# A change to a kernel

A Trainium2 kernel in raw Bass. Each change is traced through the code before it is run; then its result is given, and at the end why.

## The inputs

From the reference program:

~~~python
D_MODEL = 1024
BATCH = 1
SEQ = 512
DEPTH = 2
GRID_W = 64
CTX_LEN = 256
N_MIXERS = 4
HEAD_DIM = 64
ATTN_SCALE = HEAD_DIM ** -0.5
ROPE_THETA = 10000.0
NORM_EPS = 1e-6
Q_BLOCK = 128
N_MOD = 6
DA_HEADS = D_MODEL // (2 * HEAD_DIM)
NA_HEADS = D_MODEL // HEAD_DIM
NA_ROWS_MAX = 8
NA_COLS = 16
LRU_WIDTH = D_MODEL
LRU_BLOCK = 256
LRU_BLOCKS = LRU_WIDTH // LRU_BLOCK
LRU_CONV = 4
LRU_C = 8.0
GQA_Q_HEADS = D_MODEL // HEAD_DIM
GQA_KV_HEADS = GQA_Q_HEADS // 4
D_FF = 4 * D_MODEL
N_META = 16
BLOCK = 128
WINDOW = 128
RET_HEADS = 8
RET_QK_DIM = D_MODEL // 16
RET_V_DIM = D_MODEL // 8
ATT_Q_HEADS = 8
ATT_KV_HEADS = 2
ATT_GROUP = ATT_Q_HEADS // ATT_KV_HEADS
ATT_HEAD_DIM = D_MODEL // 16
ROPE_DIM = ATT_HEAD_DIM // 4
ROPE_THETA_2 = 500000.0
XPOS_THETA = 10000.0
D_FF_2 = 4 * D_MODEL
EPS = 1e-6
NEG_INF = -1e30
RET_QK = RET_HEADS * RET_QK_DIM
RET_V = RET_HEADS * RET_V_DIM
ATT_Q = ATT_Q_HEADS * ATT_HEAD_DIM
ATT_KV = ATT_KV_HEADS * ATT_HEAD_DIM
def setup_inputs(seed=0):
    out = dict(first_inputs(seed))
    for name, value in second_inputs(seed + 1).items():
        if name != "x":
            out[name + "_2"] = value
    return out
def setup_inputs(seed=0):
    import zlib
    import numpy as np
    out = dict(_drawn_inputs(seed))
    spreads = {}
    factors = {'norm1_g': 7.991,
     'a_q_norm_g': 8.0,
     'a_k_norm_g': 8.0,
     'a_lambda_q1': 4.96,
     'a_lambda_k1': 7.683,
     'a_lambda_q2': 4.882,
     'a_lambda_k2': 6.884,
     'a_subln_g': 3.7,
     'b_q_norm_g': 8.0,
     'b_k_norm_g': 8.0,
     'b_rpb': 23.563,
     'norm_mix_post_2': 7.536,
     'norm_ff_pre_2': 2.99,
     'norm_ff_post_2': 9.009,
     'attn_sink_2': 8.0}
    for name, (base, spread) in spreads.items():
        noise = np.random.default_rng([zlib.crc32(name.encode()), seed]).standard_normal(out[name].shape)
        drawn = base * np.exp(spread * noise) if base else spread * noise
        out[name] = jnp.asarray(drawn.astype(out[name].dtype))
    for name, factor in factors.items():
        out[name] = (out[name] * factor).astype(out[name].dtype)
    return out
~~~

## The kernel

This version passes the check below. Parts that the changes do not touch are left out, as marked.

~~~python
import itertools
from contextlib import ExitStack
import numpy as np
import concourse.bass as bass
from concourse import mybir
F32 = mybir.dt.float32
F32R = mybir.dt.float32r
ALU = mybir.AluOpType
ACT = mybir.ActivationFunctionType
AX = mybir.AxisListType.X
P = 128
D = 1024
KT = D // P
N_LAT, N_CTX, N_META = 512, 256, 16
N_ALL = N_LAT + N_CTX
N_HYB = N_META + N_LAT
# ... lines 17 to 22 left out
REL_W = N_LAT + N_HYB
# ... lines 24 to 35 left out
        self.spans, self.n, self.tiles = spans, spans[-1][1], []
        for s, (lo, hi) in enumerate(spans):
# ... lines 38 to 45 left out
    def then_inc(self, sem, value):
        return self
    def wait_ge(self, sem, value):
        return self
# ... lines 50 to 58 left out
    def tick(self, sem, *events, by=1):
        if sem not in self.sems:
            self.sems[sem] = self.new("s_" + sem)
        self.count[sem] = self.count.get(sem, 0) + by
        here = (self.sems[sem], self.count[sem])
        self.newest[sem.split("_")[0]] = here
        for event in events:
            self.place[event] = here
        return self.sems[sem], by
    def at(self, *event):
        return self.place.get(event, (None, 0))
# ... lines 70 to 75 left out
    def wait_ge(self, sem, value):
        if value > self.passed.get(id(sem), 0):
            self.passed[id(sem)] = value
            self.engine.wait_ge(sem, value)
# ... lines 80 to 160 left out
def program(nc, t):
    stack = ExitStack()
    with stack:
# ... lines 164 to 184 left out
        X = sb("residual", [P, KT, N_META + N_ALL], F32, o_x)
        SCR = sb("scratch", [P, 6, N_ALL], F32, o_scr)
# ... lines 187 to 220 left out
        HYB = N_HYB * 4
# ... lines 222 to 227 left out
        HID = [sb(f"hidden_{n}", [P, KT, N_ALL], F32R, o_r + i * HB) for i, n in enumerate(("hi", "lo"))]
# ... lines 229 to 233 left out
        WT = con("weights_T", N_ALL)
        RBC = WT[:, 0:N_HYB]
# ... lines 236 to 250 left out
        DEC = [sb(f"decay{i}", [P, REL_W], F32, o_z + 4 * HYB + 10240 + i * REL_W * 4) for i in range(3)]
# ... lines 252 to 278 left out
        tick, at, note = signals.tick, signals.at, signals.note
        OTHERS = ("pe", "act", "dve", "pool")
        ALL, LAT, HALVES = Tokens((0, N_LAT), (N_LAT, N_ALL)), Tokens((0, N_LAT)), Tokens((0, 256), (256, N_LAT))
        HYBRID, LATE = (Tokens((a, N_META + 256), (N_META + 256, N_HYB)) for a in (0, N_META))
# ... lines 283 to 323 left out
        def norm_tokens(norm):
            name, layer = norm
            if name in ("mix", "ff", "post"):
                return kept(layer)
            return HYBRID if name not in ("n1", "n2") else HALVES if norm == ("n2", 1) else ALL
# ... lines 329 to 342 left out
        def x_hyb(k):
            return X[:, k, 0:N_HYB]
# ... lines 345 to 369 left out
        def view_of(*job):
            return BANK[bank_of[job]]
        def tensor_program(e):
# ... lines 373 to 388 left out
            def close(*job):
                idle.append(bank_of[job])
# ... lines 391 to 478 left out
            def broadcast(norm, span):
                a = norm_tokens(norm).spans[span][0]
                view = take("bc", norm, span)
                e.wait_ge(*at("ri", norm, span))
                for i, lo, n in norm_tokens(norm).rows(span):
                    m = e.matmul(view[:, lo - a:lo - a + n], spread(RI[0:n, i:i + 1], P), ident[0:n, 0:n],
                                 start=True, stop=True)
                m.then_inc(*tick("pe_row", ("bc", norm, span)))
# ... lines 487 to 773 left out
            def rotate(job, x, perm, copied, tok):
                e.wait_ge(*copied)
                e.wait_ge(*at("tables"))
                for span, (lo, hi) in enumerate(tok.spans):
# ... lines 778 to 780 left out
                    close(*job, span)
            def hybrid_layer(layer):
                w_in, tok, units = f"w_in{layer}", kept(layer), WINDOW[layer]
                ready = normed(("pre", layer))
                starts = [lo for lo, _ in ROW_TILES]
                def ret_project(g):
                    b = g % 2
                    for kind in range(2 if g else 0):
                        yield from product_T(("rqk", layer, g, kind), (w_in, 4 * kind + g), U_HI, U_LO, HYBRID, ready)
                    weights = wide_weights(((w_in, 8 + 2 * g), (w_in, 9 + 2 * g)))
                    for part in range(3):
                        yield from product_N(("rv", layer, g, part), weights, U_HI, U_LO,
                                             starts[2 * part:2 * part + 2], ready, part == 2)
                        if part == 0:
                            for kind, dst in ((0, RQ), (1, RK)):
# ... lines 796 to 807 stand in the diff
                    b = g % 2
                    lo, hi = tok.spans[span]
                    for kind in range(2):
                        e.wait_ge(*at("rr", layer, g, kind))
                    for j, (k0, nk) in enumerate(ROW_TILES):
# ... lines 813 to 818 left out
                        for s in range(2):
                            close("rs", layer, g, span, j, s)
                def ret_values(g, span):
                    lo, hi = tok.spans[span]
                    e.wait_ge(*at("rvd", layer, g, 2))
                    for s in range(2):
# ... lines 825 to 827 left out
                        for j, (k0, nk) in enumerate(ROW_TILES):
# ... lines 829 to 831 left out
                        close(*job)
                def ret_statistics(g, span):
                    a = tok.spans[span][0]
                    view = take("rst", layer, g, span)
                    for s in range(2):
                        e.wait_ge(*at("rsq", layer, g, span, s))
                        for t_, (_, lo, n) in enumerate(tok.rows(span)):
# ... lines 839 to 841 left out
                    close("rst", layer, g, span)
                def ret_broadcast(g, span):
                    a = tok.spans[span][0]
                    e.wait_ge(*at("rvp", layer, g, span))
                    for s in range(2):
                        job = ("rb", layer, g, span, s)
                        view = take(*job)
                        for t_, (_, lo, n) in enumerate(tok.rows(span)):
# ... lines 850 to 853 left out
                        close(*job)
                def ret_units(g, fill):
                    ret_scores(g, 0)
# ... lines 857 to 862 stand in the diff
                    ret_statistics(g, 0)
                    fill()
                    ret_broadcast(g, 0)
# ... lines 866 to 874 left out
                for g in range(4):
                    fill = Fill(6, 2 * product_cost(HYBRID) + sum(cost_N(5)) + 1.0, ret_project(g + 1)) if g < 3 else \
# ... lines 877 to 881 left out
                def win_project(*tiles):
                    for i in tiles:
                        x, of = (AQ[:, i, :], tok) if i < 4 else (AK, HYBRID)
                        yield from product_T(("win", layer, i), (w_in, 24 + i), U_HI, U_LO, of, ready)
                        rotate(("wrot", layer, i), x, perm_rope, at("wx", layer, i), of)
                        projected.add(i)
                        yield 1.0
                run(win_project(0, 4))
                run(product_T(("wv", layer), (w_in, 29), U_HI, U_LO, HYBRID, ready))
                e.wait_ge(*at("wvx", layer))
                for part, tiles in enumerate((ROW_TILES[0:4], ROW_TILES[4:5])):
# ... lines 893 to 980 left out
        def scalar_program(e):
# ... lines 982 to 988 left out
            def split_up_to(i):
                while split_to[0] <= i and split_to[0] < len(order):
                    n = split_to[0]
                    split_to[0] += 1
                    if order[n][1]:
# ... lines 994 to 998 left out
                        e.activation(whi[s % N_SPLIT][:, 0:kt, :], raw[n % N_RAW][:, 0:kt, :], ACT.Copy).then_inc(
# ... lines 1000 to 1014 left out
            def square(norm, k, span, x, *done):
                lo, hi = norm_tokens(norm).spans[span]
                before = norm_before[norm]
                over = (span,) if norm_tokens(before) is norm_tokens(norm) else (0, 1)
                e.wait_ge(*at(*done, span))
                if k == 0:
                    for s in over:
                        e.wait_ge(*at("stat", before, s))
                    to = SCR[:, 5, lo:hi]
                else:
                    if k == 1:
                        for s in over:
                            e.wait_ge(*at("stat", before, s))
                    e.wait_ge(*at("sum", norm, k - 1 - (norm[0] != "ff"), span))
                    to = SCR[:, square_row(norm, k), lo:hi]
                e.activation(to, x[:, lo:hi], ACT.Square).then_inc(*tick("act_norm", ("sq", norm, k, span)))
            def high(norm, k, span, hhi):
                lo, hi = norm_tokens(norm).spans[span]
                if norm[0] in ("ff", "pre"):
                    e.wait_ge(*(at("xm", 1, 3, k, span) if norm == ("pre", 0) else at("px", norm_before[norm], k, span)))
# ... lines 1035 to 1057 left out
            def first_norm():
# ... lines 1059 to 1068 left out
                e.activation(SMALL[:, 2:4], SMALL[:, 0:2], ACT.Exp).then_inc(*tick("act_begin", ("lam3",)))
                e.activation(LOGD[:, :], vec("decay", 0, 32), ACT.Exp).then_inc(*tick("act_begin", ("decay",)))
                def high(k):
# ... lines 1072 to 1074 left out
                    m.then_inc(*tick("act_norm", ("hh", norm, k, 0), ("hh", norm, k, 1)))
                for k in range(KT):
# ... lines 1077 to 1079 left out
                    e.activation(FIRST_ROWS[k % 2], view_of("mod0", k)[:, 0:2 * P], ACT.Copy).then_inc(
# ... lines 1081 to 1086 left out
            def modulation(layer, m_from, m_to):
                for m0 in range(m_from, m_to, 2):
# ... lines 1089 to 1093 left out
                    e.activation(ROWS, view_of("mod", layer, m0)[:, 0:2 * P], ACT.Copy).then_inc(
                        *tick("act_mod", ("rows", layer, m0)))
                    yield 0.2
            def project_heads(layer, g, w):
# ... lines 1098 to 1120 left out
                for part in range(3):
# ... lines 1122 to 1130 left out
                    e.activation(V[b][:, 2 * part:2 * part + 2, :], tiles, ACT.Copy).then_inc(
# ... lines 1132 to 1136 left out
            def diff_units(g, fill, tail):
# ... lines 1138 to 1142 left out
                def expo(i):
                    e.wait_ge(*at("max", 0, g, i))
                    e.wait_ge(*(at("w", 0, g, i - 1) if i else at("w", 0, g - 1, 11)))
                    if DIFF[i][1] < 4:
# ... lines 1147 to 1155 left out
                        m.then_inc(*tick("act_attn", ("exp", 0, g, i), ("free", *job)))
# ... lines 1157 to 1162 left out
                def turn_weights(i):
                    e.wait_ge(*(at("o", 0, g, i - 1) if i else at("o", 0, g - 1, 11)))
                    for part, (a, c) in enumerate(ALL.spans):
                        if a >= first_key(DIFF[i][1]):
                            job = ("t", 0, g, i, part)
                            e.wait_ge(*at(*job))
                            e.activation(WT[:, a:c], view_of(*job)[:, 0:c - a], ACT.Copy).then_inc(
# ... lines 1170 to 1186 left out
            def near_units(g, fill, tail):
                def expo(i):
                    for s in range(2):
                        x = NS[i % 2][s]
                        e.wait_ge(*at("max", 1, g, i, s))
                        e.activation(x, x, ACT.Exp, bias=small(i, s), accum_out=small(i, 2 + s)).then_inc(
                            *tick("act_attn", ("w", 1, g, i, s)))
                def turn_weights(i):
                    e.wait_ge(*(at("o", 1, g, i - 1) if i else at("o", 1, g - 1, 7)))
                    for s in range(2):
                        job = ("t", 1, g, i, s)
                        e.wait_ge(*at(*job))
                        e.activation(NWT[s], view_of(*job), ACT.Copy).then_inc(
                            *tick("act_attn", ("wt", 1, g, i, s), ("free", *job)))
                def turn_out(i):
# ... lines 1202 to 1204 left out
                    e.activation(OT[:, k, 0:N_LAT].rearrange("p (r c) -> p c r", c=GRID_W)[:, 16 * qt:16 * qt + 16, :],
                                 view_of("o", 1, g, i)[:, 0:P].rearrange("p (c r) -> p c r", r=8), ACT.Copy).then_inc(
# ... lines 1207 to 1210 left out
            def attention_layer(layer, side):
# ... lines 1212 to 1214 left out
                def head_split(k):
                    e.wait_ge(*at("projected", layer, 3, "pe"))
                    e.wait_ge(*at("head", layer, k))
                    e.activation(H_HI[:, k, 0:tok.n], OT[:, k, 0:tok.n], ACT.Copy).then_inc(
# ... lines 1219 to 1237 left out
            def mlp(name, hid, tok, ends, w1, w2, finish, side=()):
                side = iter(side)
                a, n = tok.spans[0][0], tok.n
                for q in range(4):
                    for m in range(KT):
# ... lines 1243 to 1245 left out
                        for span, (lo, hi) in enumerate((ends if first else tok).spans):
# ... lines 1247 to 1250 left out
                            e.activation(SCR[:, j, lo:hi], view_of(*job)[:, 0:hi - lo], ACT.Relu).then_inc(
# ... lines 1252 to 1254 left out
                        e.activation(hid[0][:, m, a:n], SCR[:, 2 + j, a:n], ACT.Copy).then_inc(
# ... lines 1256 to 1265 left out
            def diffusion_layer(layer, side1, side2):
                attention_layer(layer, side1)
                def finish(q, m, span):
                    if q == 3 and layer == 0:
                        square(("n1", 1), m, span, x_all(m, N_ALL), "xm", layer, q, m)
# ... lines 1271 to 1276 left out
            def last_tile(m, span):
                square(("pre", 0), m, span, x_hyb(m), "xm", 1, 3, m)
                high(("pre", 0), m, span, U_HI)
            def hybrid_layer(layer):
# ... lines 1281 to 1290 stand in the diff
                        def evacuate(span, lo, hi):
                            job = ("rqk", layer, g, kind, span)
                            e.wait_ge(*at("prod", *job))
                            for other in OTHERS:
                                e.wait_ge(*at("rets", layer, g - 2, other))
                            e.activation(dst[:, b, lo:hi], view_of(*job)[:, 0:hi - lo], ACT.Copy, scale=sc).then_inc(
                                *tick("act_proj", ("rx", layer, g, kind), ("free", *job)))
# ... lines 1298 to 1315 stand in the diff
                        for span, (lo, hi) in enumerate(tok.spans):
                            e.wait_ge(*at("rgt", layer, m_, span))
                            e.activation(TMP[:, 2 + m_ % 2, lo:hi], TMP[:, m_ % 2, lo:hi], ACT.Sigmoid).then_inc(
                                *tick("act_proj", ("rsig", layer, m_, span)))
                    yield from later(product_T((w_in, 16 + m_), tok), 2, behind)
                    behind.append(sigmoid)
                def decay_strip(h):
                    e.wait_ge(*at("dlog", layer, h))
                    e.activation(DEC[h % 4][:, :], DEC[h % 4][:, :], ACT.Exp).then_inc(
                        *tick("act_attn", ("dec", layer, h)))
                def ret_out(g, span):
                    lo, hi = tok.spans[span]
                    for s in range(2):
                        job = ("ro", layer, g, span, s)
                        e.wait_ge(*at(*job))
                        e.activation(OR[:, 2 * g + s, lo:hi], view_of(*job)[:, 0:hi - lo], ACT.Copy).then_inc(
                            *tick("act_attn", ("ror", layer, g, span, s)))
                        e.wait_ge(*at("rst", *ret_before(layer, g, span)))
                        e.activation(RSQ[:, s, 0:hi - lo], view_of(*job)[:, 0:hi - lo], ACT.Square).then_inc(
                            *tick("act_attn", ("rsq", layer, g, span, s), ("free", *job)))
                def ret_units(g, fill):
                    for span in range(2):
# ... lines 1338 to 1343 stand in the diff
                    note("act", "rets", layer, g, "act")
                split_up_to(number[w_in, 9])
                decay_strip(0)
                decay_strip(1)
                run(ret_project(0))
                for g in range(4):
                    fill = Fill(6, 2 * product_cost(HYBRID) + sum(cost_N(5)) + 1.0, ret_project(g + 1)) if g < 3 else \
                        Fill(6, 4 * product_cost(tok), *(gate_retention(m_) for m_ in range(4)))
                    ret_units(g, fill)
                    fill.rest()
# ... lines 1354 to 1356 left out
                def win_project(*tiles):
                    for i in tiles:
                        x, of = (AQ[:, i, :], tok) if i < 4 else (AK, HYBRID)
                        def evacuate(span, lo, hi):
                            job = ("win", layer, i, span)
                            e.wait_ge(*at("prod", *job))
                            e.activation(x[:, lo:hi], view_of(*job)[:, 0:hi - lo], ACT.Copy, scale=SCALE).then_inc(
                                *tick("act_proj", ("wx", layer, i), ("free", *job)))
                        yield from product_T((w_in, 24 + i), of, evacuate if i < 4 else None)
                        projected.add(i)
                        yield 1.0
                run(win_project(0, 4))
                run(product_T((w_in, 29), HYBRID))
                e.wait_ge(*at("wvt", layer, 0))
                e.activation(AV[:, 0:4, :], view_of("wvt", layer, 0).rearrange("p (j c) -> p j c", c=P),
                             ACT.Copy).then_inc(*tick("act_proj", ("free", "wvt", layer, 0)))
                e.wait_ge(*at("wvt", layer, 1))
                e.activation(AV[0:N_META, 4, :], view_of("wvt", layer, 1)[0:N_META, 0:P], ACT.Copy).then_inc(
# ... lines 1375 to 1381 left out
                def expo(i):
                    _, nq, ts, _ = geometry(units[i][1])
                    for s in range(2):
                        x = WS[i % 2][s][0:nq, 0:17 + P * len(ts)]
                        e.wait_ge(*at("max", 2, layer, i, s))
                        e.activation(x, x, ACT.Exp, bias=w_small(i, s, nq), accum_out=w_small(i, 2 + s, nq)).then_inc(
                            *tick("act_attn", ("w", 2, layer, i, s)))
                def turn_weights(i):
# ... lines 1390 to 1392 left out
                    for s in range(2):
# ... lines 1394 to 1397 left out
                        e.activation(to[0:N_META, 384:384 + nq], view[0:N_META, 384:384 + nq], ACT.Copy).then_inc(
                            *tick("act_attn", ("wt", 2, layer, i, s), ("free", "t", 2, layer, i, s)))
                def turn_out(i):
# ... lines 1401 to 1403 left out
                    e.activation(OA[:, pr, q0:q0 + nq], view_of("o", 2, layer, i)[:, 0:nq], ACT.Copy).then_inc(
# ... lines 1405 to 1410 left out
                for m_ in range(KT):
                    e.activation(OR_HI[:, m_, first:], OR[:, m_, first:], ACT.Copy).then_inc(*tick("act_split", ("rh", layer, m_)))
                for m_ in range(4):
                    e.activation(OA_HI[:, m_, first:], OA[:, m_, first:], ACT.Copy).then_inc(*tick("act_split", ("ah", layer, m_)))
# ... lines 1415 to 1425 left out
                for k in range(KT):
                    e.activation(U_HI[:, k, first:], OR[:, k, first:], ACT.Copy).then_inc(*tick("act_split", ("xh", layer, k)))
                w_mo, w1 = f"w_mix_o{layer}", f"w_ff1_{layer}"
                def mixed(m_, span):
# ... lines 1430 to 1432 left out
                    e.activation(MO[:, m_, lo:hi], view_of(*job)[:, 0:hi - lo], ACT.Copy).then_inc(
# ... lines 1434 to 1443 left out
                def finish(q, m, span):
                    lo, hi = tok.spans[span]
                    if q == 0:
                        job = ("w2", ("ffn", layer), q, m, span)
                        e.wait_ge(*at("prod", *job))
                        e.activation(OR[:, m, lo:hi], view_of(*job)[:, 0:hi - lo], ACT.Copy).then_inc(
# ... lines 1450 to 1484 left out
        def vector_program(e):
# ... lines 1486 to 1516 left out
            def mean_square(norm, span):
# ... lines 1518 to 1531 left out
                m.then_inc(*tick("dve_norm", ("rs", norm, span), ("free", "stat", norm, span)))
            def rows_for_retention(layer):
                for span in range(2):
                    mean_square(("pre", layer), span)
                e.wait_ge(*at("rs", ("pre", layer), 1))
                e.tensor_scalar(RE[:, 0:5], RS[:, 0:5], EPS, None, ALU.mult)
                e.reciprocal(R2[:, 0:5], RS[:, 0:5]).then_inc(*tick("dve_norm", ("r2", layer)))
                e.wait_ge(*at("r2", layer))
            def guard(layer):
                norm, m = ("ff", layer), None
                tiles = [row for span in range(2) for row in norm_tokens(norm).rows(span)]
                for span in range(2):
                    e.wait_ge(*at("stat", norm, span))
                    e.wait_ge(*at("rs", ("post", layer - 1), span))
# ... lines 1546 to 1548 left out
                    m.then_inc(*tick("dve_norm", ("re", layer), ("free", "stat", norm, span)))
# ... lines 1550 to 1553 left out
                m.then_inc(*tick("dve_norm", ("guard", layer)))
            def normalise(norm, span):
# ... lines 1556 to 1558 left out
                def low(k):
                    e.wait_ge(*at("hh", norm, k, span))
                    e.scalar_tensor_tensor(
                        out=H_LO[:, k, lo:hi], in0=SCR[:, k % 2, lo:hi],
                        scalar=mod(layer, 0 if name == "n1" else 3, k, s), in1=H_HI[:, k, lo:hi].bitcast(F32),
                        op0=ALU.add, op1=ALU.subtract).then_inc(*tick("dve_norm", ("hl", norm, k, span)))
                e.wait_ge(*at("bc", norm, span))
                for k in range(KT):
                    if k > 1:
                        e.wait_ge(*at("hl", norm, k - 2, span))
                    e.scalar_tensor_tensor(
                        out=SCR[:, k % 2, lo:hi], in0=x_all(k, hi)[:, lo:hi], scalar=GS[:, 2 * k + s:2 * k + s + 1],
                        in1=view_of("bc", norm, span)[:, 0:hi - lo], op0=ALU.mult, op1=ALU.mult).then_inc(
                        *tick("dve_norm", ("nt", norm, k, span), ("free", "bc", norm, span)))
# ... lines 1573 to 1576 left out
            def low_part(norm, k, span):
                lo, hi = norm_tokens(norm).spans[span]
                gain = vec("ff_pre" if norm[0] == "ff" else "mix_pre", KT * norm[1] + k)
                e.wait_ge(*at("hh", norm, k, span))
                e.scalar_tensor_tensor(
                    out=U_LO[:, k, lo:hi], in0=x_hyb(k)[:, lo:hi], scalar=gain, in1=U_HI[:, k, lo:hi].bitcast(F32),
                    op0=ALU.mult, op1=ALU.subtract).then_inc(*tick("dve_norm", ("hl", norm, k, span)))
            def post_norm(norm, span, behind):
                lo, hi = norm_tokens(norm).spans[span]
                y, gain = (MO, "mix_post") if norm[0] == "mix" else (OR, "ff_post")
                e.wait_ge(*at("bc", norm, span))
                for k in range(KT):
                    tmp, x = SCR[:, k % 2, lo:hi], x_hyb(k)[:, lo:hi]
                    if k > 1:
                        e.wait_ge(*at("px", norm, k - 2, span))
                    e.scalar_tensor_tensor(
# ... lines 1593 to 1600 stand in the diff
                if behind:
                    low_part(behind, KT - 1, span)
            def turn(post, norm, count, last, splits):
                rows = post or (norm if norm[0] in ("n1", "n2") else None)
                for i in range(count):
                    last(i, 0)
                if rows and not post:
                    gain_scale(norm)
                tiles = [post_norm(post, span, norm) if post else normalise(norm, span) if rows else iter(())
# ... lines 1610 to 1627 left out
            def modulation(layer, m_from, m_to):
                def add_bias(m0):
                    e.wait_ge(*at("modq", layer, m0))
                    e.tensor_tensor(MOD[layer][:, 2 * m0:2 * m0 + 4].rearrange("p (m s) -> p m s", s=2),
                                    view_of("mod", layer, m0)[:, 256:260].rearrange("p (m s) -> p m s", s=2),
                                    vec("b_mod", 48 * layer + m0, 2).unsqueeze(2).to_broadcast([P, 2, 2]),
                                    ALU.add).then_inc(
# ... lines 1635 to 1643 left out
            def first_norm():
                norm = ("n1", 0)
                for k in range(1, KT - 1):
                    e.wait_ge(*at("sq", norm, k))
                    e.wait_ge(*at("sum", norm, k - 1))
                    e.tensor_tensor(SCR[:, 5, :], SCR[:, 5, :], SCR[:, 3 + k % 2, :], ALU.add).then_inc(
# ... lines 1650 to 1664 left out
                def low(k):
# ... lines 1666 to 1670 left out
                    m.then_inc(*tick("dve_norm", ("hl", norm, k, 0), ("hl", norm, k, 1)))
                for k in range(KT):
                    e.wait_ge(*at("modq0", k))
                    e.tensor_tensor(ms[:, :, k, :], view_of("mod0", k)[:, 256:260].rearrange("p (v s) -> p v s", v=2),
                                    bias[:, :, k:k + 1].to_broadcast([P, 2, 2]), ALU.add).then_inc(
# ... lines 1676 to 1682 left out
                    for span, (a, b) in enumerate(ALL.spans):
                        e.wait_ge(*at("bc", norm, span))
# ... lines 1685 to 1693 left out
            def gain_scale(norm):
# ... lines 1695 to 1705 left out
                m.then_inc(*tick("dve_norm", ("gs", norm)))
                e.wait_ge(*at("gs", norm))
            def add_residual(layer, v, k, job, span, a, b, events, *earlier):
# ... lines 1709 to 1711 left out
                e.scalar_tensor_tensor(out=x_all(k, b)[:, a:b], in0=view_of(*job, span)[:, 0:b - a],
                                       scalar=mod(layer, v, k, stream(a)), in1=x_all(k, b)[:, a:b], op0=ALU.mult,
                                       op1=ALU.add).then_inc(*tick("dve_norm", *events, ("free", *job, span)))
            def project_heads(layer, g, w):
# ... lines 1716 to 1719 left out
                def finish(hh, kind):
                    if layer == 0:
# ... lines 1722 to 1730 left out
                        e.tensor_tensor(xl, r1, r2, ALU.add).then_inc(*tick("dve_proj", ("xr", layer, g, hh, kind)))
# ... lines 1732 to 1770 left out
            def diff_units(g, fill, tail):
# ... lines 1772 to 1792 left out
                def expo(i):
# ... lines 1794 to 1797 left out
                    if qt < 4:
                        sums = small(i, 10, 2)
                        e.tensor_tensor(sums, small(i, 6, 2), small(i, 8, 2), ALU.add).then_inc(
# ... lines 1801 to 1811 left out
                    e.scalar_tensor_tensor(out=SCR[:, 2 + i % 2, k0:N_ALL], in0=SCR[:, 1, k0:N_ALL], scalar=small(i, 15),
                                           in1=SCR[:, 0, k0:N_ALL], op0=ALU.mult, op1=ALU.add).then_inc(
# ... lines 1814 to 1886 left out
            def mlp(name, hid, tok, w1, w2, finish, side=()):
                side = iter(side)
                a, n = tok.spans[0][0], tok.n
                for q in range(4):
                    for m in range(KT):
# ... lines 1892 to 1897 left out
                        e.tensor_tensor(SCR[:, 2 + j, a:n], SCR[:, j, a:n], SCR[:, j, a:n], ALU.mult).then_inc(
# ... lines 1899 to 1930 left out
            def rotate(x, job, sin, j, earlier, cos_part, event, tok):
# ... lines 1932 to 1941 left out
                e.tensor_tensor(x[:, first:], r1[:, first:], r2[:, first:], ALU.add).then_inc(*tick("dve_proj", event))
            def hybrid_layer(layer):
# ... lines 1944 to 1946 left out
                def centre_values(g, part, rows, nj):
# ... lines 1948 to 1954 left out
                    e.tensor_reduce(sums, v, AX, ALU.add).then_inc(*tick("dve_proj", ("rsum", layer, g, part)))
                    e.wait_ge(*at("rsum", layer, g, part))
                    e.scalar_tensor_tensor(
                        out=RV[g % 2][0:rows, 2 * part:2 * part + nj, :].rearrange("p j (s c) -> p (j s) c", s=2),
                        in0=sums.unsqueeze(2).to_broadcast([rows, 2 * nj, P]), scalar=-1.0 / P, in1=v, op0=ALU.mult,
                        op1=ALU.add).then_inc(*tick("dve_proj", ("rvd", layer, g, part), ("free", *job)))
# ... lines 1961 to 1976 left out
                def gate_retention(m_):
# ... lines 1978 to 1986 left out
                    def evacuate(span, lo, hi):
                        job = ("rg", layer, m_, span)
                        e.wait_ge(*at("prod", *job))
                        e.wait_ge(*at("rbc", layer))
# ... lines 1991 to 1996 left out
                        e.tensor_tensor(s1[:, lo:hi], view_of(*job)[:, 0:hi - lo], RBC[:, lo:hi], ALU.mult).then_inc(
# ... lines 1998 to 2000 left out
                def decay_strip(h):
                    x = DEC[h % 4][:, :]
                    lf, lb = (LOGD[:, 16 * layer + 8 * i + h:16 * layer + 8 * i + h + 1] for i in range(2))
                    e.wait_ge(*at("tables"))
                    e.wait_ge(*at("logd"))
                    for s in range(2):
                        e.wait_ge(*at("sd", layer, h // 2 - 2, 1, s))
                    e.tensor_scalar(x, rel, lb, -1.0, ALU.mult, ALU.mult).then_inc(
                        *tick("dve_attn", ("dpart", layer, h)))
                    e.wait_ge(*at("dpart", layer, h))
                    e.scalar_tensor_tensor(out=x, in0=rel, scalar=lf, in1=x, op0=ALU.mult, op1=ALU.min).then_inc(
                        *tick("dve_attn", ("dlog", layer, h)))
                def ret_decay(g, span):
                    lo, hi = tok.spans[span]
                    for s in range(2):
                        e.wait_ge(*at("dec", layer, 2 * g + s))
# ... lines 2017 to 2082 left out
                def win_project(*tiles):
                    for i in tiles:
                        x, of = (AQ[:, i, :], tok) if i < 4 else (AK, HYBRID)
                        def evacuate(span, lo, hi):
                            job = ("win", layer, i, span)
                            e.wait_ge(*at("prod", *job))
                            e.wait_ge(*at("rbc", layer))
                            e.tensor_tensor(x[:, lo:hi], view_of(*job)[:, 0:hi - lo], RBC[:, lo:hi], ALU.mult).then_inc(
# ... lines 2091 to 2098 left out
                def evacuate_v(span, lo, hi):
                    job = ("wv", layer, span)
                    e.wait_ge(*at("prod", *job))
                    e.tensor_tensor(OA[:, 3, lo:hi], view_of(*job)[:, 0:hi - lo], RBC[:, lo:hi], ALU.mult).then_inc(
# ... lines 2103 to 2106 left out
                def score(i):
# ... lines 2108 to 2112 left out
                    for s in range(2):
# ... lines 2114 to 2119 left out
                        e.scalar_tensor_tensor(out=x[:, 17:17 + nb], in0=view[0:nq, N_META:N_META + nb], scalar=root,
                                               in1=mask, op0=ALU.mult, op1=ALU.add).then_inc(
# ... lines 2122 to 2151 left out
                for m_ in range(KT):
                    j = m_ % 2
                    for part, gate, wo, kt in ((0, 30 + m_, (f"w_ret_o{layer}", m_), KT),
                                               (1, 38 + m_, (f"w_att_o{layer}", m_), 4)):
                        s_ = TMP[:, 2 * part + j, :]
                        def gate_rows(span, lo, hi):
# ... lines 2158 to 2161 left out
                            e.tensor_tensor(s_[:, lo:hi], view_of(*job)[:, 0:hi - lo], RBC[:, lo:hi], ALU.mult).then_inc(
# ... lines 2163 to 2172 left out
                    e.tensor_tensor(OR[:, m_, first:], TMP[:, j, first:], TMP[:, 2 + j, first:], ALU.add).then_inc(
# ... lines 2174 to 2187 left out
            def add_part(layer, q, m, span):
# ... lines 2189 to 2192 left out
                e.tensor_tensor(OR[:, m, lo:hi], view_of(*job)[:, 0:hi - lo], OR[:, m, lo:hi], ALU.add).then_inc(
# ... lines 2194 to 2203 left out
            e.tensor_reduce(SMALL[:, 0:2], both, AX, ALU.add).then_inc(*tick("dve_begin", ("lam2",)))
# ... lines 2205 to 2212 left out
            turn(None, ("pre", 0), TURN, lambda i, span: mlp_residual(1)(3, m0 + i, span, HALVES),
# ... lines 2214 to 2216 left out
            turn(("post", 0), ("pre", 1), TURN, lambda i, span: add_part(0, 3, m0 + i, span),
                 {0: ("w_in1", 0), 1: ("w_in1", 4), 2: ("w_in1", 8)})
            hybrid_layer(1)
            turn(("post", 1), None, TURN, lambda i, span: add_part(1, 3, m0 + i, span), {})
            note("dve", "all", "dve")
        def pool_program(e):
# ... lines 2223 to 2226 left out
            def add_square(norm, k, *spans):
                for span in spans:
                    lo, hi = norm_tokens(norm).spans[span]
                    if 0 < k < KT - 1:
                        e.wait_ge(*at("sq", norm, k, span))
                        e.wait_ge(*at("sum", norm, k - 1, span))
                        e.tensor_tensor(SCR[:, 5, lo:hi], SCR[:, 5, lo:hi], SCR[:, square_row(norm, k), lo:hi],
                                        ALU.add).then_inc(
                            *tick("pool_norm", ("sum", norm, k, span)))
            def inverse_rms(norm, span):
                rows = norm_tokens(norm).rows(span)
                c = slice(rows[0][0], rows[-1][0] + 1)
                e.wait_ge(*at("expo"))
                e.wait_ge(*at("rs", norm, span))
                for other in range(2):
# ... lines 2242 to 2247 stand in the diff
                for i in range(count):
# ... lines 2249 to 2256 stand in the diff
                    yield 0.7
                    yield 0.2
            def project_heads(layer, g):
# ... lines 2260 to 2293 left out
            def diff_units(g, fill, tail):
                def values(i):
                    e.wait_ge(*at("rms", 0, g, i))
                    e.tensor_scalar(small(i, 16), small(i, 14), 1.0 / P, small(i, 13), ALU.mult, ALU.add).then_inc(
# ... lines 2298 to 2304 left out
            def near_units(g, fill, tail):
                def bands(n):
# ... lines 2307 to 2315 left out
                    for s in range(2):
                        x = BAND[(n + s) % 8][:, :, :]
                        e.wait_ge(*at("rpb", n + s))
                        e.tensor_tensor(x, x, outside[kind].unsqueeze(2).to_broadcast([P, 32, 8]), ALU.add).then_inc(
# ... lines 2320 to 2332 left out
            def to_rows(k):
                x, tmp = X[:, k, N_META:N_META + N_LAT], WT[:, 0:N_LAT]
# ... lines 2335 to 2337 left out
                e.tensor_copy(tmp.rearrange("p (r c) -> p c r", c=GRID_W),
                              x.rearrange("p (c r) -> p c r", r=8)).then_inc(*tick("pool_norm", ("gridx", k)))
                e.wait_ge(*at("gridx", k))
                e.tensor_copy(x, tmp).then_inc(*tick("pool_norm", ("grid", k)))
# ... lines 2342 to 2351 left out
                attention_groups(layer, count, units, lambda h: project_heads(layer, h), side, split_heads, output_part)
                fence("wo", layer)
                turn(("n2", layer), KT)
                fence("mlp", layer)
# ... lines 2356 to 2370 stand in the diff
                            for kind, dst in ((0, RQ), (1, RK)):
                                e.wait_ge(*at("tables"))
                                e.wait_ge(*at("rx", layer, g, kind))
# ... lines 2374 to 2380 left out
                def ret_units(g, fill):
                    for span in range(2):
# ... lines 2383 to 2387 left out
                        e.tensor_tensor(ret_var(g, span, 1), ret_var(g, span, 0),
                                        EXPO[:, 0:6].rearrange("p (s t) -> p s t", s=2), ALU.pow).then_inc(
                            *tick("pool_attn", ("rvp", layer, g, span)))
# ... lines 2391 to 2396 stand in the diff
                    fill = Fill(6, 2 * product_cost(HYBRID) + sum(cost_N(5)) + 1.0, ret_project(g + 1)) if g < 3 else \
                        Fill(6, 4 * product_cost(tok), *(gate_retention(m_) for m_ in range(4)))
                    ret_units(g, fill)
# ... lines 2400 to 2402 left out
                def win_project(*tiles):
                    for i in tiles:
                        x, of = (AQ[:, i, :], tok) if i < 4 else (AK, HYBRID)
# ... lines 2406 to 2414 left out
                        projected.add(i)
# ... lines 2416 to 2444 left out
            e.dma_start(SCR[:, 0, 0:256], t["lambdas"]).then_inc(*tick("dma_lambdas", ("lambdas",), by=16))
            e.dma_start(X[:, :, 0:N_META], t["meta"]).then_inc(*tick("dma_meta", ("meta",), by=16))
            e.memset(EXPO[:, :], -0.5).then_inc(*tick("pool_norm", ("expo",)))
# ... lines 2448 to 2456 left out
            for m in range(KT - TURN):
                add_square(("pre", 0), m, 0, 1)
# ... lines 2459 to 2461 left out
            turn(("pre", 0), TURN)
            hybrid_layer(0)
            turn(("post", 0), TURN)
            hybrid_layer(1)
            turn(("post", 1), TURN)
            note("pool", "all", "pool")
        def sync_program(e):
# ... lines 2469 to 2477 left out
            for n, (key, split) in enumerate(order):
# ... lines 2479 to 2484 left out
                    e.wait_ge(*at("lo", n - N_RAW))
                elif n >= N_RAW:
                    e.wait_ge(*at(*done_with[n - N_RAW]))
# ... lines 2488 to 2494 stand in the diff
            for engine in OTHERS:
                e.wait_ge(*at("all", engine))
        for count in (tensor_program, scalar_program, vector_program, pool_program, sync_program):
# ... lines 2498 to 2590 left out
    rows = lambda x: np.ascontiguousarray(x.reshape(-1, KT, P).transpose(2, 1, 0))
# ... lines 2592 to 2631 left out
~~~

## The check

Each version is built for the chip and then run in the instruction-level simulator with its race detector on. The run must end, and the outputs must be finite and agree with the reference within bounds. A version can fail by a data race, a semaphore race, a deadlock, NaN or inf, wrong values, a read of memory that it has not written, or a refusal by the build. The simulator fills memory that was never written with NaN and refuses most reads of bytes that still belong to an earlier tile.

## Change 1, to the kernel above

~~~diff
--- before.py
+++ after.py
@@ -796,12 +796,9 @@
                                 rotate(("rrot", layer, g, kind), dst[:, b, :], perm_xpos,
                                        at("rx", layer, g, kind), HYBRID)
                             yield 1.0
-                        for span in range(0 if g else 2):
-                            if part == 1:
+                        if (g, part) == (0, 2):
+                            for span in range(2):
                                 statistics(("pre", layer), span)
-                            if part == 2:
-                                broadcast(("pre", layer), span)
-                                close("bc", ("pre", layer), span)
                 def gate_retention(m_):
                     yield from product_T(("rg", layer, m_), (w_in, 16 + m_), U_HI, U_LO, tok, ready)
                 def ret_scores(g, span):
@@ -857,6 +854,9 @@
                     if g:
                         ret_broadcast(g - 1, 1)
                     fill()
+                    for span in range(0 if g else 2):
+                        broadcast(("pre", layer), span)
+                        close("bc", ("pre", layer), span)
                     ret_values(g, 0)
                     ret_scores(g, 1)
                     fill()
@@ -1281,10 +1281,6 @@
                 w_in, tok, units = f"w_in{layer}", kept(layer), WINDOW[layer]
                 first = tok.spans[0][0]
                 fence("ret", layer)
-                if layer:
-                    for span in range(2):
-                        for k in range(KT):
-                            square(("pre", layer), k, span, x_hyb(k), "px", ("post", layer - 1), k)
                 def ret_project(g):
                     b = g % 2
                     for kind, dst, sc in ((0, RQ, SCALE), (1, RK, 1.0)):
@@ -1298,18 +1294,14 @@
                         if g:
                             yield from product_T((w_in, 4 * kind + g), HYBRID, evacuate)
                         else:
+                            for k in range(KT if layer else 0):
+                                square(("pre", layer), k, kind, x_hyb(k), "px", ("post", layer - 1), k)
                             for span, (lo, hi) in enumerate(HYBRID.spans):
                                 evacuate(span, lo, hi)
                     for part, nj in ((0, 2), (1, 2), (2, 1)):
                         yield from product_N((w_in, 8 + 2 * g), nj)
                         if part == 0:
                             yield 1.0
-                    if g == 0:
-                        for span, (lo, hi) in enumerate(HYBRID.spans):
-                            e.wait_ge(*at("bc", ("pre", layer), span))
-                            e.activation(RBC[:, lo:hi], view_of("bc", ("pre", layer), span)[:, 0:hi - lo],
-                                         ACT.Copy).then_inc(
-                                *tick("act_norm", ("rbc", layer), ("free", "bc", ("pre", layer), span)))
                 behind = []
                 def gate_retention(m_):
                     def sigmoid():
@@ -1338,6 +1330,11 @@
                         if g < 3:
                             decay_strip(2 * g + 2 + span)
                         fill()
+                        for part, (lo, hi) in enumerate(() if g or span else HYBRID.spans):
+                            job = ("bc", ("pre", layer), part)
+                            e.wait_ge(*at(*job))
+                            e.activation(RBC[:, lo:hi], view_of(*job)[:, 0:hi - lo], ACT.Copy).then_inc(
+                                *tick("act_norm", ("rbc", layer), ("free", *job)))
                         ret_out(g, span)
                         fill()
                         fill()
@@ -1593,8 +1590,9 @@
                         out=tmp, in0=y[:, k, lo:hi], scalar=vec(gain, KT * norm[1] + k),
                         in1=view_of("bc", norm, span)[:, 0:hi - lo], op0=ALU.mult, op1=ALU.mult).then_inc(
                         *tick("dve_norm", ("pt", norm, k, span), ("free", "bc", norm, span)))
-                    e.wait_ge(*at("pt", norm, k, span))
-                    e.tensor_tensor(x, x, tmp, ALU.add).then_inc(*tick("dve_norm", ("px", norm, k, span)))
+                    if k % 2 == 0:
+                        e.wait_ge(*at("pt", norm, k, span))
+                        e.tensor_tensor(x, x, tmp, ALU.add).then_inc(*tick("dve_norm", ("px", norm, k, span)))
                     if behind and k:
                         low_part(behind, k - 1, span)
                     yield
@@ -2242,6 +2240,12 @@
                     e.wait_ge(*at("bc", inverse_before(norm), other))
                 e.tensor_tensor(RI[:, c], RS[:, c], EXPO[:, c], ALU.pow).then_inc(
                     *tick("pool_norm", ("ri", norm, span)))
+            def add_tile(norm, k, span):
+                lo, hi = norm_tokens(norm).spans[span]
+                x = x_hyb(k)[:, lo:hi]
+                e.wait_ge(*at("pt", norm, k, span))
+                e.tensor_tensor(x, x, SCR[:, k % 2, lo:hi], ALU.add).then_inc(
+                    *tick("pool_norm", ("px", norm, k, span)))
             def turn(rows, count):
                 for i in range(count):
                     add_square(rows, KT - count + i, 0)
@@ -2249,8 +2253,14 @@
                     add_square(rows, KT - count + i, 1)
                     if rows[0] != "pre" and i == STAT_AT[count]:
                         inverse_rms(rows, 0)
+                if rows[0] in ("mix", "post"):
+                    add_tile(rows, 1, 0)
+                    add_tile(rows, 3, 0)
                 if rows[0] != "pre":
                     inverse_rms(rows, 1)
+                for k, span in ((5, 0), (7, 0), (1, 1), (3, 1), (5, 1), (7, 1)):
+                    if rows[0] in ("mix", "post"):
+                        add_tile(rows, k, span)
             def modulation(m_from, m_to):
                 for m0 in range(m_from, m_to, 2):
                     yield 0.7
@@ -2356,15 +2366,13 @@
             def hybrid_layer(layer):
                 tok, units = kept(layer), WINDOW[layer]
                 fence("ret", layer)
-                if layer:
-                    for span in range(2):
-                        for k in range(KT):
-                            add_square(("pre", layer), k, span)
                 def ret_project(g):
                     b = g % 2
                     for kind in range(2 if g else 0):
                         for lo, hi in HYBRID.spans:
                             yield from cost_T(hi - lo)
+                    for k in range(KT if layer and not g else 0):
+                        add_square(("pre", layer), k, 0)
                     for part in range(3):
                         yield from cost_N((2, 2, 1)[part])
                         if part == 0:
@@ -2391,6 +2399,8 @@
                         fill()
                     note("pool", "rets", layer, g, "pool")
                 run(ret_project(0))
+                for k in range(KT if layer else 0):
+                    add_square(("pre", layer), k, 1)
                 for span in range(2):
                     inverse_rms(("pre", layer), span)
                 for g in range(4):
@@ -2488,7 +2498,8 @@
                 e.dma_start(raw[n % N_RAW][:, 0:kt, :].rearrange("p k c -> p (k c)"), src).then_inc(
                     *tick(f"dma_raw{n % N_RAW}", ("raw", n), by=16))
             for span, (lo, hi) in enumerate(LATE.spans):
-                e.wait_ge(*at("px", ("post", 1), KT - 1, span))
+                for k in (KT - 2, KT - 1):
+                    e.wait_ge(*at("px", ("post", 1), k, span))
                 e.dma_start(t["out"][:, :, lo - N_META:hi - N_META], X[:, :, lo:hi]).then_inc(
                     *tick("dma_out", ("stored",), by=16))
             e.wait_ge(*at("stored"))
~~~

### Trace

1. The diff in order.
 - PE `ret_project`: for g=0 both `statistics` calls move from part 1 to part 2. `broadcast` and `close("bc", ...)` leave.
 - PE `ret_units(0)`: the two broadcasts (one bank job per span) enter before `ret_values(0, 0)`.
 - ACT `hybrid_layer(1)`: the block of 16 squares before retention leaves.
 - ACT `ret_project(0)`: eight squares enter per `kind`, with `kind` used as the span, before that kind's evacuations. The RBC copy leaves.
 - ACT `ret_units(0)`, span 0: the RBC copy enters before `ret_out`.
 - DVE `post_norm`: the residual add stays for even k only.
 - Pool: new `add_tile` for odd k reads `SCR[:, k % 2]`, updates X and ticks `pool_norm`.
 - Pool `turn`: eight `add_tile` calls, placed around `inverse_rms(rows, 1)`.
 - Pool `hybrid_layer(1)`: the sum block leaves. Span 0 sums go inside `ret_project(0)`, span 1 sums after `run(ret_project(0))`.
 - Sync: the output store waits for k=6 and k=7.

2. Odd residual tiles, memory side. At k=1 DVE writes SCR row 1 and ticks `pt`. Pool waits `pt`, reads row 1, adds into X and ticks `px`. At k=3 DVE has `e.wait_ge(*at("px", norm, k - 2, span))`, so row 1 is not overwritten while Pool reads it; k=5 and k=7 repeat this. Even k keeps the DVE add. Both operands of the Pool add are SBUF, and no PSUM is touched, so the Trainium skill's bar on GpSimd and PSUM is kept. Each Pool core owns the same 16 partitions in each instruction, and the add is elementwise.

3. Does DVE read an odd X tile too early in `low_part(behind, k - 1, span)`? It waits `hh`, which ACT ticks in `high` only after waiting `px` of that tile. The chain Pool, ACT, DVE orders the read.

4. Output store: px(6) comes from DVE and px(7) from Pool. Pool issues (1), (3), (5), (7) per span, each `pool_norm` count above the previous, so px(7) covers the odd tiles. DVE's px(6) covers the even ones in the same way. Both are awaited, which closes this store.

5. Can Pool and DVE block each other within `turn`? Pool adds (1,0) and (3,0) after its span 1 sums, and (5,0) after `inverse_rms(rows, 1)`. DVE needs px(1,0) at k=3 and px(3,0) at k=5. Whether DVE issues its span 1 residuals and mean square before those points is decided in lines 1610 to 1627, which are left out. This stays open.

6. RBC copy: `broadcast` waits `ri`, and Pool issues `inverse_rms` after `ret_project(0)`. ACT waits `bc` before copying into RBC. The printed RBC readers wait `rbc`: `gate_retention`, `win_project`. `evacuate_v` follows `win_project` on DVE. In ACT, the evacuations of g=1 carry only a Copy of product values and do not read RBC.

7. Statistics at part 2 of PE: in layer 1 they need all squares and sums of both spans. Who supplies span 1, and when? The suppliers are ACT's `kind` 1 squares and Pool's block after `run(ret_project(0))`. These have to be traced against each other.

8. Span 0, layer 1, g=0. ACT at `kind` 0 runs `square(("pre", 1), k, 0, ...)`. The wait is `at("sum", norm, k - 1 - (norm[0] != "ff"), span)`; "pre" is not "ff", so it is sum k-2.
 - k=1 gives index -1 and k=2 gives index 0. Pool makes sums only for `0 < k < KT - 1`, so no tick stands for these and they pass at once.
 - k=3 waits sum(1, span 0), and k=7 waits sum(5, span 0).
 Pool in `ret_project(0)` has `range(2 if g else 0)` empty, then `add_square(("pre", layer), k, 0)` for k=0..7, ahead of its part loop. Sums 1 to 6 of span 0 are issued, each after its own square. ACT then evacuates `kind` 0 and ticks rx(1, 0, 0). Span 0 completes.

9. Span 1, same place. ACT turns to `kind` 1 and runs squares k=0, 1, 2 of span 1. At k=3 it waits sum(("pre",1), 1, span 1). Pool issues that tick only in the block `for k in range(KT if layer else 0): add_square(("pre", layer), k, 1)`, which stands after `run(ret_project(0))`. Can Pool get through `ret_project(0)` first? Its part 0 reads `for kind, dst in ((0, RQ), (1, RK))`, then `e.wait_ge(*at("rx", layer, g, kind))`. This `if part == 0` branch has no condition on g, so it runs for g=0.

10. Who ticks rx(1, 0, 1)? Only ACT's `evacuate` of `kind` 1: `*tick("act_proj", ("rx", layer, g, kind), ...)`. `at` gives the last tick of the event, the second span's evacuation. Both evacuations stand after the eight span 1 squares in the same ACT stream. So:
 - ACT stands at square k=3, span 1, waiting for Pool's sum(1, span 1), with rx(1, 0, 1) behind it.
 - Pool stands at the wait on rx(1, 0, 1), with sum(1, span 1) behind it.
 The Trainium skill's PSUM page calls these engine queues strict FIFO, so neither passes its wait.

11. Could the waits be skipped through `self.passed`? The awaited `pool_norm` value is above every span 0 sum, since the counter only grows, and ACT cannot have passed a count that Pool has not reached. The awaited `act_proj` value is likewise the newest of that project. Neither is elided. Before the change, all 16 squares and all sums stood before `ret_project(0)` on both engines, so the cycle did not exist. In layer 0 `range(KT if layer else 0)` is empty and the cycle is absent; it closes in layer 1.

12. Weighing: steps 2, 3, 4 and 6 show ordered accesses. Step 5 is open, and if it failed it would also be a mutual wait. The cycle of steps 9 and 10 rests on printed lines and holds on every schedule. The forecast is that the run stops in `hybrid_layer(1)`, with ACT and Pool waiting on each other.

Verdict before the run: it deadlocks (chance of passing: 3 in 100).

### Result

The version deadlocked.

~~~text
DeadlockException: Deadlock detected!
simulate(): machine quiescent with 56 timeline(s) still parked — deadlock:
  core 0 I-20443: parked on SemWait { wait: SyncWait { sync_type: semaphore, id: 111, ant_name: Some("s_act_proj"), wait_mode: sem_ge_imm, wait_value: Some(182), wait_reg: None }, receive_overhead_ns: 29 }
  core 0 I-
~~~

## Trying a fix

Step 10 found it: Pool waits for rx(1, 0, 1) before the span 1 sums that ACT's squares need. The message's s_act_proj >= 182 is likely this rx wait on Pool or in PE's rotate; the rest is cut. Span 1 sums must precede Pool's part loop.

~~~diff
--- before.py
+++ after.py
@@ -2372,6 +2372,7 @@
                         for lo, hi in HYBRID.spans:
                             yield from cost_T(hi - lo)
-                    for k in range(KT if layer and not g else 0):
-                        add_square(("pre", layer), k, 0)
+                    for span in range(2 if layer and not g else 0):
+                        for k in range(KT):
+                            add_square(("pre", layer), k, span)
                     for part in range(3):
                         yield from cost_N((2, 2, 1)[part])
@@ -2400,6 +2401,4 @@
                     note("pool", "rets", layer, g, "pool")
                 run(ret_project(0))
-                for k in range(KT if layer else 0):
-                    add_square(("pre", layer), k, 1)
                 for span in range(2):
                     inverse_rms(("pre", layer), span)
~~~

Pool now issues both spans' sums before any rx wait. ACT's kind 0 evacuations need no Pool rotation, so its kind 1 squares and then rx(1, 0, 1) can follow. No tick is added or lost. DVE rotation scratch might overlap the later squares' rows, and the moved broadcasts or the residual split might hide another fault in left-out lines; a pass still looks likely. Chance of passing: 77 in 100.

The patched version passed the check.

The pass confirms the cycle: both edits are empty in layer 0, and they only move Pool's span 1 sums. The patch cures the fault. It puts Pool's sums back in the order that they had before change 1, while ACT's squares stay inside `ret_project(0)`. That the span 1 sums "must precede Pool's part loop" was too strict: it is enough that the sums which ACT waits for stand before Pool's wait on rx(1, 0, 1). Kind 0's share did not have to wait, so this is slightly more order than needed. The scratch doubt was a guess at left-out lines. The patched version was not run on a chip.

## Why change 1 failed

The deciding rule comes from the code: an increment must not stand, in its own stream, behind a wait that can pass only after that increment. The PSUM page calls the ScalarE and GpSimdE queues strict FIFO, so a chip would hang too (not run).

Before the change the lines were protected by position: ACT issued all its squares, and Pool all its sums, ahead of `ret_project(0)`, so no `rx` event stood between them.

The trace in hindsight. The forecast was right, and steps 8 to 10, which decided it, hold. The message alone did not place the stop in `hybrid_layer(1)`. The patched run does, since both edits act only where `layer` is not 0.

Step 6 is incomplete: `gate_rows` is also a printed RBC reader, and its waits are left out. Step 5 rested on left-out `turn` lines and stayed open. The patched version keeps the same `add_tile` order, so that doubt is settled for the simulator. Step 7's need for both spans at the statistics also leans on left-out lines, but the cycle does not use it.

To carry over. When waits or increments are moved within an engine's stream, list for each wait concerned where its increment is issued on the other engine, which waits stand before it there, and whether one of those needs an increment that now stands behind the first wait. Do this for each span and layer separately, since span 0 or layer 0 can be clean while the next one closes a cycle.
